# A change to a kernel

A Trainium2 kernel in raw Bass. Each change is traced through the code before it is run; then its result is given, and at the end why.

## The inputs

From the reference program:

~~~python
D_MODEL = 2048
BATCH = 1
SEQ = 256
DEPTH = 2
N_A = DEPTH // 2
N_B = DEPTH - N_A
DIFF_HEADS = 16
DIFF_HEAD_DIM = D_MODEL // DIFF_HEADS // 2
DIFF_V_DIM = 2 * DIFF_HEAD_DIM
SB_HEADS = 16
SB_HEAD_DIM = D_MODEL // SB_HEADS
D_FF = -(-8 * D_MODEL // (3 * 256)) * 256
N_BUCKETS = 32
MAX_DISTANCE = 128
Q_BLOCK = 128
RMS_EPS = 1e-5
kernel_name = "yoco_diff_stickbreaking_trunk"
_drawn_inputs = setup_inputs
def setup_inputs(seed: int = 0) -> dict:
    key = jax.random.key(seed)
    ks = jax.random.split(key, 20)
    D, F = D_MODEL, D_FF
    f32 = jnp.float32
    def w(k, shape, fan_in):
        return jax.random.normal(k, shape, f32) * (fan_in ** -0.5)
    def gain(k, shape):
        return 1.0 + 0.02 * jax.random.normal(k, shape, f32)
    return {
        "x": jax.random.normal(ks[0], (BATCH, SEQ, D), f32),
        "rel_bias": 0.5 * jax.random.normal(ks[1], (N_BUCKETS, DIFF_HEADS), f32),
        "attn_norm_g": gain(ks[2], (DEPTH, D)),
        "ffn_norm_g": gain(ks[3], (DEPTH, D)),
        "diff_w_qkv": w(ks[4], (N_A, D, 3 * D), D),
        "diff_w_o": w(ks[5], (N_A, D, D), D),
        "diff_lambda_q1": 0.1 * jax.random.normal(ks[6], (N_A, DIFF_HEAD_DIM), f32),
        "diff_lambda_k1": 0.1 * jax.random.normal(ks[7], (N_A, DIFF_HEAD_DIM), f32),
        "diff_lambda_q2": 0.1 * jax.random.normal(ks[8], (N_A, DIFF_HEAD_DIM), f32),
        "diff_lambda_k2": 0.1 * jax.random.normal(ks[9], (N_A, DIFF_HEAD_DIM), f32),
        "diff_subln_g": gain(ks[10], (N_A, DIFF_V_DIM)),
        "kv_norm_g": gain(ks[11], (D,)),
        "sb_w_kv": w(ks[12], (D, 2 * D), D),
        "sb_w_q": w(ks[13], (N_B, D, D), D),
        "sb_w_o": w(ks[14], (N_B, D, D), D),
        "ffn_w_gate": w(ks[15], (DEPTH, D, F), D),
        "ffn_w_up": w(ks[16], (DEPTH, D, F), D),
        "ffn_w_down": w(ks[17], (DEPTH, F, D), F),
        "final_norm_g": gain(ks[18], (D,)),
    }
def setup_inputs(seed=0):
    import zlib
    import numpy as np
    out = dict(_drawn_inputs(seed))
    spreads = {}
    factors = {'ffn_norm_g': 3.427,
     'diff_lambda_q1': 2.866,
     'diff_lambda_k2': 8.0,
     'diff_subln_g': 3.328,
     'kv_norm_g': 18.65,
     'final_norm_g': 8.072}
    for name, (base, spread) in spreads.items():
        noise = np.random.default_rng([zlib.crc32(name.encode()), seed]).standard_normal(out[name].shape)
        drawn = base * np.exp(spread * noise) if base else spread * noise
        out[name] = __import__('jax').numpy.asarray(drawn.astype(out[name].dtype))
    for name, factor in factors.items():
        out[name] = (out[name] * factor).astype(out[name].dtype)
    return out
~~~

## The kernel

This version passes the check below. Parts that the changes do not touch are left out, as marked.

~~~python
from collections import namedtuple
from contextlib import ExitStack
import numpy as np
import concourse.bass as bass
from concourse import mybir
F32 = mybir.dt.float32
F32R = mybir.dt.float32r
ALU = mybir.AluOpType
ACT = mybir.ActivationFunctionType
P = 128
D = 2048
S = 256
DEPTH = 2
HEADS = 16
HALF_DIM = 64
D_FF = 5632
EPS = 1e-5
LAMBDA_INIT = 0.2
N_BUCKETS, MAX_DISTANCE = 32, 128
MASKED = -1e30
LN_EXP = "natural_log_exp_and_others"
XT = D // P
CHUNKS = (16, 16, 12)
assert sum(CHUNKS) * P == D_FF
FULL, SHORT = 16, 12
HEAD_UNITS = 3 * HEADS
O_BASE = HEAD_UNITS
# ... lines 28 to 35 left out
FULL_PER_LAYER = UNITS_PER_LAYER - XT
SLOTS = 4
TOK = S // P
Unit = namedtuple("Unit", "n slot lap")
def unit(base, per_group, g, off):
    return Unit(base + per_group * g + off, off % SLOTS,
                base // SLOTS + per_group // SLOTS * g + off // SLOTS)
def wait(eng, sem, value):
    if not (isinstance(value, int) and value <= 0):
        eng.wait_ge(sem, value)
def stand_alone(eng):
    eng.nop(nofuse=True)
def for_groups(eng, n, body, peel_first=False, peel_last=False):
    lo, hi = (1 if peel_first else 0), (n - 1 if peel_last else n)
    if peel_first:
        body(0)
    if hi > lo:
        with eng.Fori(lo, hi) as g:
            body(g)
    if peel_last:
        body(n - 1)
# ... lines 57 to 59 left out
X_HEADS = [0, 0]
# ... lines 61 to 63 left out
for _l in range(DEPTH):
    _x += HEADS
    X_HEADS[_l] = _x
    _x += XT
    X_O[_l] = _x
    for _i, _c in enumerate(CHUNKS):
        _x += _c
        X_ACT[_l][_i] = _x
# ... lines 72 to 77 stand in the diff
    ctx = ExitStack()
    with ctx:
        def sb(name, shape, dt=F32):
            return ctx.enter_context(nc.sbuf_tensor(name, shape, dt))
        def sem(name):
            return ctx.enter_context(nc.semaphore(name))
        raw = sb("raw", [P, SLOTS, FULL * P])
        w_hi = sb("w_hi", [P, 4, FULL * P // 2], F32R)
        w_lo = sb("w_lo", [P, 4, FULL * P // 2], F32R)
        xa = sb("xa", [P, XT, 2 * S], F32R)
        xb = sb("xb", [P, XT, 2 * S], F32R)
        xc = sb("xc", [P, XT, 2 * S], F32R)
        h = sb("h", [P, XT, S])
        tmp = sb("tmp", [P, 2, S])
# ... lines 92 to 97 stand in the diff
        ones = sb("ones", [P, P])
        neg_tri = sb("neg_tri", [P, P])
        neg_ones = sb("neg_ones", [P, P])
        gain = sb("gain", [P, N_GAINS])
        gain_sub = sb("gain_sub", [P, 1])
        eps = sb("eps", [P, 1])
        lam_in = sb("lam_in", [P, 4, HALF_DIM])
        lam_s = sb("lam_s", [P, 8])
        bias = sb("bias", [P, 2, S])
# ... lines 107 to 123 left out
        bank = [ctx.enter_context(nc.psum_tensor(f"bank{i}", [P, 512], F32)) for i in range(SLOTS)]
        ps_s = [ctx.enter_context(nc.psum_tensor(f"ps_s{i}", [P, 512], F32)) for i in range(2)]
        ps_x = ctx.enter_context(nc.psum_tensor("ps_x", [P, 512], F32))
        ps_y = ctx.enter_context(nc.psum_tensor("ps_y", [P, 512], F32))
        all_banks = [bank[0], ps_y, ps_x] + ps_s + bank[1:]
        landed = [sem(f"landed{i}") for i in range(SLOTS)]
        x_landed = [sem(f"x_landed{i}") for i in range(4)]
        consts_landed = sem("consts_landed")
        rows_landed = sem("rows_landed")
# ... lines 133 to 144 stand in the diff
        tmp_ready = sem("tmp_ready")
        summed = sem("summed")
        took = sem("took")
        x_hi = sem("x_hi")
        x_lo = sem("x_lo")
        sq_ready = sem("sq_ready")
        ssq_added = sem("ssq_added")
# ... lines 152 to 157 stand in the diff
        exp_ready = sem("exp_ready")
        dve_chain = sem("dve_chain")
        bias_chain = sem("bias_chain")
# ... lines 161 to 171 left out
        o_normed = sem("o_normed")
        lam_sums = sem("lam_sums")
        lam_exps = sem("lam_exps")
# ... lines 175 to 181 stand in the diff
        stick_exp = sem("stick_exp")
        stick_masked = sem("stick_masked")
        silu_ready = sem("silu_ready")
# ... lines 185 to 191 left out
        def x_tile(buf, t):
            if isinstance(t, int):
                return buf[:, t, 0:S], buf[:, t, S:2 * S]
            return (buf[:, bass.ds(t, 1), 0:S].rearrange("p a s -> p (a s)"),
                    buf[:, bass.ds(t, 1), S:2 * S].rearrange("p a s -> p (a s)"))
        def h_tile(t):
            return h[:, t, :] if isinstance(t, int) else h[:, bass.ds(t, 1), :].rearrange("p a s -> p (a s)")
        def g_col(base, t):
            return gain[:, base + t:base + t + 1] if isinstance(t, int) else gain[:, bass.ds(base + t, 1)]
        def feeds(layer, section):
            if section == "o":
                return [(xa, G_FFN[layer])]
            return [(xa, G_ATTN[1]), (xb, G_KV)] if layer == 0 else []
        block = ctx.enter_context(nc.Block())
        @block.sync
        def _(sp):
            x_fourth = D // 4
            for c in range(4):
# ... lines 210 to 215 left out
                if c == 2:
                    sp.dma_start(raw[:, 0, :], w_full[0]).then_inc(landed[0], 16)
            sp.dma_start(sc[0:N_BUCKETS, 0, 0:HEADS], rel_bias).then_inc(rows_landed, 16)
            sp.dma_start(onehot, bucket_rows).then_inc(rows_landed, 16)
            def load(u, row, src):
                wait(sp, lo_ready, 2 * (u.n - SLOTS) + 2)
                width = FULL * P if src is w_full else SHORT * P
                sp.dma_start(raw[:, u.slot, 0:width], src[row]).then_inc(landed[u.slot], 16)
            def load_bias(head, b):
                wait(sp, max_ready, 2 * (head - 1))
                rows = bass.AP(tensor=bias_rows.tensor, offset=head * 3 * P, ap=[[1, P], [1, S]])
                sp.dma_start(bias[:, b, :], rows).then_inc(bias_landed[b], 16)
            def head_group(g):
                for j in range(4):
                    for r in range(3):
# ... lines 231 to 236 stand in the diff
                        sp.wait_ge(rows_copied, 1)
                        sp.dma_start(bias_rows, rows_sb).then_inc(rows_stored, 16)
                        sp.wait_ge(rows_stored, 16)
                    load_bias(4 * g + j, j % 2)
            for_groups(sp, HEADS // 4, head_group, peel_first=True)
# ... lines 242 to 252 left out
            for b in range(4):
                for t in range(TOK):
                    sp.wait_ge(y_copied, TOK * b + t + 1)
                    sp.dma_start(out[t * P:(t + 1) * P, b * 512:(b + 1) * 512],
                                 raw[:, t, b * 512:(b + 1) * 512]).then_inc(out_stored, 16)
            sp.wait_ge(out_stored, 16 * 4 * TOK)
        @block.tensor
        def _(pe):
            mm = nc.tensor.matmul
            def tile_products(b, u, i, kt, x_buf, n_half, first, last):
                s, o = i // n_half, i % n_half * P
                k = half(u, s)
                mm(bank[b][:, :], w_hi[:, k, o:o + P], x_buf[:, kt, :], start=first, stop=False)
# ... lines 266 to 272 stand in the diff
                    if per_tile:
                        pe.wait_ge(x_lo, x_count - per_tile * (n_tiles - 1 - kt))
                    elif kt == 0:
                        pe.wait_ge(x_lo, x_count - 1)
                    elif kt == n_tiles - 1:
                        pe.wait_ge(x_lo, x_count)
                    last = tile_products(u.slot, u, kt, kt, x_buf, pe_half, kt == 0, kt == n_tiles - 1)
# ... lines 280 to 286 stand in the diff
            def turn_v(i, layer):
                n = HEADS * layer + i
                pe.wait_ge(took, UNITS_PER_LAYER * layer + 3 * i + 3)
                if layer == 0:
                    wait(pe, o_copied, i)
                else:
                    wait(pe, x_lo, X_DOWN0 + i)
                for t in range(TOK):
                    last = nc.tensor.transpose(ps_y[:, t * P:(t + 1) * P], v_t[:, t * P:(t + 1) * P], ident[:, :])
                last.then_inc(v_turned, 1)
# ... lines 297 to 305 left out
            def attention0(r, i):
                new = not isinstance(i, int) or i < HEADS
                prev = not isinstance(i, int) or 1 <= i <= HEADS
                prev2 = not isinstance(i, int) or i >= 2
                if r == 0:
                    if prev:
                        turn_v(i - 1, 0)
                    if prev2:
                        pe.wait_ge(o_squared, i - 1)
                        wait(pe, a_copied, i - 1)
                        mm(ps_x[:, 0:S], ones[:, :], o_sq[:, :], start=True, stop=True).then_inc(o_ss, 1)
# ... lines 317 to 323 stand in the diff
                elif r == 2:
                    if prev:
# ... lines 326 to 331 stand in the diff
                            mm(ps_s[m][:, 0:P], q_t[rows, 0:P], k_t[rows, 0:P], start=True, stop=True)
                            last = mm(ps_s[m][:, P:3 * P], q_t[rows, P:S], k_t[rows, :], start=True, stop=True,
                                      skip_group_check=True)
                            last.then_inc(scores_full, 1)
            def attention1(r, i):
                new = not isinstance(i, int) or i < HEADS
                prev = not isinstance(i, int) or 1 <= i <= HEADS
# ... lines 339 to 356 left out
            for t in range(XT):
                if t % 4 == 0:
                    pe.wait_ge(x_landed[t // 4], 16)
                for k in range(TOK):
                    last = nc.tensor.transpose(all_banks[t // 2][:, (t % 2 * TOK + k) * P:(t % 2 * TOK + k + 1) * P],
# ... lines 362 to 368 left out
            for layer in range(DEPTH):
                base = layer * UNITS_PER_LAYER
                attention = attention0 if layer == 0 else attention1
                def head_group(g):
                    for j in range(4):
                        i = 4 * g + j
                        for r in range(3):
                            kv = layer == 1 and r > 0
                            first = isinstance(g, int) and j == 0 and r == 0
                            products(unit(base, 12, g, 3 * j + r), xb if kv else xa, FULL,
# ... lines 379 to 381 left out
                            attention(r, i)
                for_groups(pe, HEADS // 4, head_group, peel_first=True)
                heads_out = xb if layer == 0 else xc
                for a in range(4):
# ... lines 386 to 394 stand in the diff
                        for n in range(4):
                            if kt == 0:
                                pe.wait_ge(summed, u.n + n - SLOTS + 1)
# ... lines 398 to 405 stand in the diff
                with pe.Fori(1, XT // SLOTS) as g:
                    o_group(g)
                for c, tiles in enumerate(CHUNKS):
                    def gu_group(g):
                        for j in range(SLOTS):
                            first = c == 0 and isinstance(g, int) and j == 0
                            products(unit(base + GU_BASE[c], SLOTS, g, j), xa, FULL, X_O[layer], int(first))
# ... lines 413 to 420 left out
            for t in range(XT):
                b = t // 4 % 4
                pe.wait_ge(y_made, t + 1)
                for k in range(TOK):
                    dst = (bank + ps_s + [ps_x, ps_y])[4 * k + b]
                    if t % 4 == 0 and k == 1 and b == 2:
                        pe.wait_ge(rs_ready, 5)
                    last = nc.tensor.transpose(dst[:, t % 4 * P:(t % 4 + 1) * P], h[:, t, k * P:(k + 1) * P],
# ... lines 429 to 432 left out
        def _(act):
            f = nc.scalar.activation
            def split(u, tiles):
                w = tiles // 2 * P
                for s in range(2):
                    if s == 0:
                        act.wait_ge(landed[u.slot], 16 * u.lap + 16)
                    wait(act, used, 2 * u.n + s - 3)
                    f(w_hi[:, half(u, s), 0:w], raw[:, u.slot, s * w:(s + 1) * w], ACT.Copy).then_inc(hi_ready, 1)
            def read_out(u, full=None):
                act.wait_ge(used, 2 * u.n + 2 if full is None else full)
                wait(act, summed, u.n - 1)
                f(tmp[:, u.slot % 2, :], bank[u.slot][:, S:2 * S], ACT.Copy).then_inc(tmp_ready, 1)
            def feed(n, dst, count):
                for d, (buf, g) in enumerate(dst):
                    stand_alone(act)
                    f(x_tile(buf, n)[0], h_tile(n), ACT.Copy, scale=g_col(g, n)).then_inc(x_hi, 1)
            def square(n, done):
# ... lines 451 to 468 stand in the diff
                prev2 = not isinstance(i, int) or i >= 2
                if r == 0:
                    if prev:
                        act.wait_ge(v_turned, i)
                        wait(act, o_full, i - 1)
                        f(v_tok[:, :], ps_y[:, 0:S], ACT.Copy).then_inc(v_copied, 1)
                    if prev2:
                        act.wait_ge(o_ss, i - 1)
                        wait(act, o_normed, i - 2)
                        f(o_sq[:, :], ps_x[:, 0:S], ACT.Ln, bias=eps[:, 0:1], scale=1.0 / P).then_inc(o_ln, 1)
                        act.wait_ge(o_ln, i - 1)
                        f(o_rs[:, :], o_sq[:, :], ACT.Exp, scale=-0.5).then_inc(o_rs_ready, 1)
# ... lines 481 to 484 left out
                elif r == 2:
# ... lines 486 to 489 left out
                    if new:
                        for m in range(2):
                            act.wait_ge(max_ready, 2 * i + m + 1)
                            for q, cols in enumerate((slice(0, P), slice(P, 3 * P))):
                                c = 2 * m + q
                                last = f(sc[:, m, cols], sc[:, m, cols], ACT.Exp, bias=small[:, c:c + 1],
                                         accum_out=small[:, 4 + c:5 + c])
                            last.then_inc(exp_ready, 1)
            def attention1(r, i):
# ... lines 499 to 506 left out
                elif r == 2:
                    if prev:
                        act.wait_ge(o_full, HEADS + i)
                        stand_alone(act)
                        f(x_tile(xc, i - 1)[0], ps_y[:, 0:S], ACT.Copy).then_inc(x_hi, 1)
                    if new:
                        act.wait_ge(scores_full, 2 * HEADS + i + 1)
                        wait(act, cum_full, i)
                        f(sc[:, 1, :], ps_s[0][:, 0:3 * P], ACT.Abs).then_inc(sp_parts, 1)
                        act.wait_ge(sp_parts, 3 * i + 1)
                        f(sc[:, 1, :], sc[:, 1, :], ACT.Exp, scale=-1.0).then_inc(sp_parts, 1)
                        act.wait_ge(sp_parts, 3 * i + 2)
                        f(sc[:, 1, :], sc[:, 1, :], ACT.Ln, bias=1.0).then_inc(sp_parts, 1)
            nc.scalar.preload_act_table_set(LN_EXP)
            act.wait_ge(consts_landed, 32)
# ... lines 522 to 533 stand in the diff
                base = layer * UNITS_PER_LAYER
                attention = attention0 if layer == 0 else attention1
                if layer > 0:
                    nc.scalar.preload_act_table_set(LN_EXP)
                def head_group(g):
                    for j in range(4):
                        for r in range(3):
# ... lines 541 to 569 stand in the diff
                                      2 * layer + 1)
                for c, tiles in enumerate(CHUNKS):
                    last_chunk = c == len(CHUNKS) - 1
                    n_groups = 2 * tiles // SLOTS
                    pairs = base // UNITS_PER_LAYER * sum(CHUNKS) + sum(CHUNKS[:c])
                    def gu_group(g):
                        for j in range(SLOTS):
# ... lines 577 to 583 stand in the diff
                            pair = 2 * g + j // 2
                            if j % 2 == 0:
                                f(gate_silu[:, :], gate[:, :], ACT.Silu).then_inc(silu_ready, 1)
                            else:
                                stand_alone(act)
                                f(x_tile(xc, pair)[0], hidden[:, :], ACT.Copy).then_inc(x_hi, 1)
                    for_groups(act, n_groups, gu_group, peel_first=c == 0, peel_last=last_chunk)
                    norm = 2 * layer + 2 if last_chunk else None
                    n_down = XT // SLOTS
                    def down_group(g):
                        for j in range(SLOTS):
                            if not last_chunk:
                                nxt = FULL
                            elif last_two(g, n_down, j):
                                nxt = 0 if layer == DEPTH - 1 else FULL
                            else:
                                nxt = SHORT
                            residual_unit(unit(base + DOWN_BASE[c], SLOTS, g, j), SLOTS * g + j, nxt,
# ... lines 602 to 608 stand in the diff
                for k in range(TOK):
                    f(raw[:, k, b * 512:(b + 1) * 512], spare[4 * k + b][:, :], ACT.Copy).then_inc(y_copied, 1)
        @block.vector
        def _(dve):
            v = nc.vector
            def split(u, tiles):
                w = tiles // 2 * P
                for s in range(2):
                    dve.wait_ge(hi_ready, 2 * u.n + s + 1)
                    k = half(u, s)
                    v.tensor_tensor(w_lo[:, k, 0:w], raw[:, u.slot, s * w:(s + 1) * w],
                                    w_hi[:, k, 0:w].bitcast(F32), ALU.subtract).then_inc(lo_ready, 1)
            def read_out(u):
                dve.wait_ge(tmp_ready, u.n + 1)
# ... lines 623 to 628 stand in the diff
                    dve.wait_ge(x_hi, count + d + 1)
                    v.scalar_tensor_tensor(lo, h_tile(n), g_col(g, n), hi.bitcast(F32),
                                           ALU.mult, ALU.subtract).then_inc(x_lo, 1)
            def attention0(r, i, b=0, lap=0):
                new = not isinstance(i, int) or i < HEADS
                prev = not isinstance(i, int) or 1 <= i <= HEADS
                prev2 = not isinstance(i, int) or i >= 2
                if r == 0 and prev:
# ... lines 637 to 642 left out
                    for q, cols in enumerate((slice(0, P), slice(P, 3 * P))):
                        last = v.tensor_scalar(sc[:, 1, cols], sc[:, 1, cols], small[:, 12 + q:13 + q], None, ALU.mult)
                    last.then_inc(dve_chain, 1)
                    dve.wait_ge(dve_chain, 3 * (i - 1) + 3)
                    for q, cols in enumerate((slice(0, P), slice(P, 3 * P))):
                        last = v.scalar_tensor_tensor(sc[:, 0, cols], sc[:, 0, cols], small[:, 8 + q:9 + q],
                                                      sc[:, 1, cols], ALU.mult, ALU.add)
                    last.then_inc(a_ready, 1)
                elif r == 1:
# ... lines 652 to 655 left out
                    if prev2:
                        hi, lo = x_tile(xb, i - 2)
# ... lines 658 to 667 left out
            def biased_scores(i, b, lap):
# ... lines 669 to 672 left out
                for m in range(2):
# ... lines 674 to 677 left out
                    last = v.tensor_tensor_reduce(sc[:, m, P:3 * P], ps_s[m][:, P:3 * P], rev[:, :], 1.0, MASKED,
# ... lines 679 to 683 left out
            def attention1(r, i, b=0, lap=0):
                new = not isinstance(i, int) or i < HEADS
                prev = not isinstance(i, int) or 1 <= i <= HEADS
                if r == 2:
                    if prev:
                        hi, lo = x_tile(xc, i - 1)
                        dve.wait_ge(x_hi, X_DOWN0 + i)
                        v.tensor_tensor(lo, ps_y[:, 0:S], hi.bitcast(F32), ALU.subtract).then_inc(x_lo, 1)
                    if new:
                        dve.wait_ge(sp_parts, 3 * i + 3)
                        v.scalar_tensor_tensor(sc[:, 0, :], ps_s[0][:, 0:3 * P], 0.0, sc[:, 1, :],
                                               ALU.max, ALU.add).then_inc(sp_ready, 1)
            v.memset(sc[N_BUCKETS:N_BUCKETS + 1, 0, 0:HEADS], MASKED).then_inc(rel_made, 1)
            dve.wait_ge(consts_landed, 32)
# ... lines 698 to 713 stand in the diff
            v.tensor_tensor(lam_s[:, 4:5], lam_s[:, 3:4], lam_s[:, 2:3], ALU.subtract).then_inc(lam_made, 1)
            dve.wait_ge(lam_made, 1)
            v.tensor_scalar(lam_s[:, 5:6], lam_s[:, 4:5], -LAMBDA_INIT, None, ALU.add).then_inc(lam_made, 1)
            dve.wait_ge(lam_made, 2)
            dve.wait_ge(sub_made, 1)
            for layer in range(DEPTH):
                base = layer * UNITS_PER_LAYER
                attention = attention0 if layer == 0 else attention1
                def head_group(g):
# ... lines 723 to 747 stand in the diff
                                      X_HEADS[layer] + SLOTS * g + j)
                for c, tiles in enumerate(CHUNKS):
                    last_chunk = c == len(CHUNKS) - 1
                    n_groups = 2 * tiles // SLOTS
                    pairs = layer * sum(CHUNKS) + sum(CHUNKS[:c])
                    x_before = X_ACT[layer][c] - tiles
# ... lines 754 to 759 stand in the diff
                            if j % 2 == 1:
# ... lines 761 to 767 stand in the diff
                        for j in range(SLOTS):
                            if not last_chunk:
                                nxt = FULL
                            elif last_two(g, n_down, j):
                                nxt = 0 if layer == DEPTH - 1 else FULL
                            else:
                                nxt = SHORT
                            n = SLOTS * g + j
# ... lines 776 to 781 stand in the diff
                                       ALU.mult, ALU.mult).then_inc(y_made, 1)
        @block.gpsimd
        def _(pool):
            p = nc.gpsimd
# ... lines 786 to 799 stand in the diff
                p.tensor_tensor(ssq[:, :], ssq[:, :], sq[:, :], ALU.add).then_inc(ssq_added, 1)
# ... lines 801 to 809 stand in the diff
                    pool.wait_ge(o_rs_ready, i - 1)
                    p.tensor_tensor(o_rs[:, :], o_raw[:, :], o_rs[:, :], ALU.mult).then_inc(o_normed, 1)
            def diagonals(buf):
# ... lines 813 to 825 left out
            for layer in range(DEPTH):
                base = layer * UNITS_PER_LAYER
                attention = attention0 if layer == 0 else attention1
                def head_group(g):
                    for j in range(4):
                        i = 4 * g + j
                        for r in range(3):
# ... lines 833 to 841 left out
                            p.tensor_tensor((q_t, k_t, v_t)[r][:, :], total[:, u.slot % 2, :],
                                            (rs_q if r == 0 else rs)[:, :], ALU.mult).then_inc(took, 1)
                            attention(r, i)
                for_groups(pool, HEADS // 4, head_group, peel_first=True)
                for r in range(3):
                    attention(r, HEADS)
                if layer == 0:
                    attention(0, HEADS + 1)
                def residual_unit(u, n, count):
                    pool.wait_ge(summed, u.n + 1)
                    p.tensor_tensor(h_tile(n), h_tile(n), total[:, u.slot % 2, :], ALU.add).then_inc(took, 1)
                    if count is not None:
                        add_square(count)
# ... lines 855 to 861 stand in the diff
                    def gu_group(g):
                        for j in range(SLOTS):
                            u = unit(base + GU_BASE[c], SLOTS, g, j)
                            if c == 0 and isinstance(g, int) and j == 0:
                                clear_squares(2 * layer + 1)
                                pool.wait_ge(rs_ready, 2 * layer + 2)
                            pair = 2 * g + j // 2
                            pool.wait_ge(summed, u.n + 1)
                            if j % 2 == 0:
                                p.tensor_tensor(gate[:, :], total[:, u.slot % 2, :], rs[:, :], ALU.mult)\
                                 .then_inc(took, 1)
# ... lines 873 to 875 left out
                            else:
                                pool.wait_ge(w_ready, pairs + pair + 1)
                                pool.wait_ge(x_lo, X_ACT[layer][c] - tiles + pair)
                                p.tensor_tensor(hidden[:, :], total[:, u.slot % 2, :], gate_w[:, :], ALU.mult)\
                                 .then_inc(took, 1)
                    for_groups(pool, 2 * tiles // SLOTS, gu_group, peel_first=c == 0)
                    def down_group(g):
# ... lines 883 to 889 stand in the diff
    exact = N_BUCKETS // 2
    n = np.arange(3 * P - (P - 1))
# ... lines 892 to 898 left out
def weight_units(inputs):
# ... lines 900 to 902 left out
    full = np.empty((DEPTH * FULL_PER_LAYER, P, FULL * P), np.float32)
    short = np.empty((DEPTH * XT, P, SHORT * P), np.float32)
    for layer in range(DEPTH):
# ... lines 906 to 934 left out
def kernel(**inputs):
# ... lines 936 to 938 left out
    full, short = weight_units(inputs)
# ... lines 940 to 960 left out
~~~

## The check

Each version is built for the chip and then run in the instruction-level simulator with its race detector on. The run must end, and the outputs must be finite and agree with the reference within bounds. A version can fail by a data race, a semaphore race, a deadlock, NaN or inf, wrong values, a read of memory that it has not written, or a refusal by the build. The simulator fills memory that was never written with NaN and refuses most reads of bytes that still belong to an earlier tile.

## Change 1, to the kernel above

~~~diff
--- before.py
+++ after.py
@@ -72,6 +72,7 @@
     if _l == 0:
         _x += 2 * XT
 X_DOWN0 = X_ACT[0][2] + 2 * XT
+NORM_STEPS = 3
 G_ATTN, G_FFN, G_KV, G_FINAL, G_SUBLN = (0, 16), (32, 48), 64, 80, 96
 N_GAINS = 97
 def trunk(nc, w_full, w_short, x, gains, lambdas, rel_bias, bucket_rows, bias_rows, out):
@@ -92,6 +93,9 @@
         total = sb("total", [P, 2, S])
         rs = sb("rs", [P, S])
         rs_q = sb("rs_q", [P, S])
+        mean_sq = sb("mean_sq", [P, S])
+        token_sq = sb("token_sq", [P, TOK, 4])
+        token_ss = sb("token_ss", [P, TOK])
         ssq = sb("ssq", [P, S])
         sq = sb("sq", [P, S])
         ident = sb("ident", [P, P])
@@ -133,12 +137,16 @@
         rows_stored = sem("rows_stored")
         bias_landed = [sem(f"bias_landed{i}") for i in range(2)]
         out_stored = sem("out_stored")
+        eps_made = sem("eps_made")
         consts_made = sem("consts_made")
         rel_made = sem("rel_made")
         rows_full = sem("rows_full")
         rows_copied = sem("rows_copied")
         turned_in = sem("turned_in")
         h_made = sem("h_made")
+        token_squared = sem("token_squared")
+        token_summed = sem("token_summed")
+        ssq_placed = sem("ssq_placed")
         hi_ready = sem("hi_ready")
         lo_ready = sem("lo_ready")
         used = sem("used")
@@ -152,6 +160,9 @@
         ssq_zeroed = sem("ssq_zeroed")
         norm_full = sem("norm_full")
         norm_ln = sem("norm_ln")
+        rs_rough = sem("rs_rough")
+        norm_chain = sem("norm_chain")
+        rs_refined = sem("rs_refined")
         rs_ready = sem("rs_ready")
         scores_full = sem("scores_full")
         max_ready = sem("max_ready")
@@ -175,7 +186,6 @@
         lam_made = sem("lam_made")
         sub_made = sem("sub_made")
         sp_parts = sem("sp_parts")
-        act_chain = sem("act_chain")
         sp_ready = sem("sp_ready")
         sp_masked = sem("sp_masked")
         cum_full = sem("cum_full")
@@ -231,6 +241,7 @@
                         u = unit(0, 12, g, 3 * j + r)
                         if isinstance(g, int) and u.n in (2, 3):
                             wait(sp, turned_in, XT // 2)
+                            wait(sp, token_squared, 4 * TOK)
                         if not (isinstance(g, int) and u.n == 0):
                             load(u, u.n, w_full)
                     if isinstance(g, int) and j == 0:
@@ -266,7 +277,10 @@
                 return mm(bank[b][:, 0:S], w_lo[:, k, o:o + P], x_buf[:, kt, 0:S], start=False, stop=last)
             def products(u, x_buf, n_tiles, x_count, per_tile=0):
                 pe_half = n_tiles // 2
-                wait(pe, summed, u.n - SLOTS + 1)
+                if isinstance(u.n, int) and u.n < SLOTS:
+                    pe.wait_ge(h_made, all_banks.index(bank[u.slot]) + 1)
+                else:
+                    wait(pe, summed, u.n - SLOTS + 1)
                 for kt in range(n_tiles):
                     if kt % pe_half == 0:
                         wait(pe, lo_ready, 2 * u.n + kt // pe_half + 1)
@@ -280,7 +294,11 @@
                     if kt % pe_half == pe_half - 1:
                         last.then_inc(used, 1)
             def norm_sum(n):
-                pe.wait_ge(ssq_added, XT * (n + 1))
+                if n == 0:
+                    pe.wait_ge(ssq_placed, TOK)
+                    pe.wait_ge(h_made, 3)
+                else:
+                    pe.wait_ge(ssq_added, XT * n)
                 wait(pe, o_ln, HEADS if n >= 1 else 0)
                 wait(pe, rs_ready, n)
                 mm(ps_x[:, 0:S], ones[:, :], ssq[:, :], start=True, stop=True).then_inc(norm_full, 1)
@@ -317,7 +335,7 @@
                 elif r == 1 and prev:
                     pe.wait_ge(a_ready, i)
                     wait(pe, o_ln, i - 1)
-                    wait(pe, norm_ln, 1)
+                    wait(pe, rs_ready, 1)
                     for b in range(3):
                         last = nc.tensor.transpose(ps_x[:, b * P:(b + 1) * P], sc[:, 0, b * P:(b + 1) * P], ident[:, :])
                     last.then_inc(a_turned, 1)
@@ -326,6 +344,8 @@
                         weigh_v(i - 1, 0)
                     if new:
                         pe.wait_ge(took, 3 * i + 2)
+                        if isinstance(i, int) and i == 0:
+                            pe.wait_ge(h_made, 5)
                         wait(pe, max_ready, 2 * i)
                         for m in range(2):
                             rows = slice(m * HALF_DIM, (m + 1) * HALF_DIM)
@@ -386,9 +406,6 @@
                     u = unit(base + O_BASE, SLOTS, 0, a)
                     for kk in range(4):
                         kt = 4 * a + kk
-                        if kt == XT - 1:
-                            if layer == 0:
-                                attention(0, HEADS + 1)
                         wait(pe, x_lo, X_HEADS[layer] - XT + kt + 1)
                         if kk % 2 == 0:
                             pe.wait_ge(lo_ready, 2 * u.n + kk // 2 + 1)
@@ -398,8 +415,10 @@
                             last = tile_products(n, u, 4 * kk + n, kt, heads_out, 8, kt == 0, kt == XT - 1)
                         if kk % 2 == 1:
                             last.then_inc(used, 1)
-                    if a < 3:
-                        attention(a, HEADS)
+                        if kt in (3, 5, 9):
+                            attention((3, 5, 9).index(kt), HEADS)
+                        elif kt == 12 and layer == 0:
+                            attention(0, HEADS + 1)
                 def o_group(g):
                     for j in range(SLOTS):
                         products(unit(base + O_BASE, SLOTS, g, j), heads_out, FULL, X_HEADS[layer])
@@ -451,18 +470,11 @@
                 wait(act, ssq_added, done)
                 stand_alone(act)
                 f(sq[:, :], h_tile(n), ACT.Square).then_inc(sq_ready, 1)
-            def norm_scale(n, q_scale):
+            def norm_scale(n):
                 act.wait_ge(norm_full, n + 1)
-                f(ssq_ln, ps_x[:, 0:S], ACT.Ln, bias=eps[:, 0:1], scale=1.0 / D).then_inc(norm_ln, 1)
+                f(rs[:, :], ps_x[:, 0:S], ACT.Ln, bias=eps[:, 0:1], scale=1.0 / D).then_inc(norm_ln, 1)
                 act.wait_ge(norm_ln, n + 1)
-                f(rs[:, :], ssq_ln, ACT.Exp, scale=-0.5).then_inc(act_chain, 1)
-                act.wait_ge(act_chain, chain_next())
-                f(rs_q[:, :], rs[:, :], ACT.Copy, scale=q_scale).then_inc(rs_ready, 1)
-            ssq_ln = rs_q[:, :]
-            chain = [0]
-            def chain_next():
-                chain[0] += 1
-                return chain[0]
+                f(rs[:, :], rs[:, :], ACT.Exp, scale=-0.5).then_inc(rs_rough, 1)
             def attention0(r, i):
                 new = not isinstance(i, int) or i < HEADS
                 prev = not isinstance(i, int) or 1 <= i <= HEADS
@@ -522,12 +534,17 @@
             act.wait_ge(lam_sums, 2)
             f(lam_s[:, 2:4], lam_s[:, 0:2], ACT.Exp).then_inc(lam_exps, 1)
             f(gain_sub[:, 0:1], gain[:, G_SUBLN:G_SUBLN + 1], ACT.Copy, scale=1.0 - LAMBDA_INIT).then_inc(sub_made, 1)
-            act.wait_ge(ssq_zeroed, 1)
+            act.wait_ge(eps_made, 1)
             for t in range(XT):
-                act.wait_ge(h_made, t // 2 + 1)
-                feed(t, [(xa, G_ATTN[0])], t)
-                square(t, t)
-                if t == 7:
+                if t % 4 == 0:
+                    act.wait_ge(x_landed[t // 4], 16)
+                    for k in range(TOK):
+                        f(xb[:, t // 2 + k, :], raw[:, 2 + k, t * P:(t + 4) * P], ACT.Square,
+                          accum_out=token_sq[:, k, t // 4:t // 4 + 1]).then_inc(token_squared, 1)
+                act.wait_ge(turned_in, t // 2 + 1)
+                f(x_tile(xa, t)[0], all_banks[t // 2][:, t % 2 * S:(t % 2 + 1) * S], ACT.Copy,
+                  scale=g_col(G_ATTN[0], t)).then_inc(x_hi, 1)
+                if t == 11:
                     split(unit(0, SLOTS, 0, 0), FULL)
             split(unit(0, SLOTS, 0, 1), FULL)
             for layer in range(DEPTH):
@@ -541,29 +558,36 @@
                             off = 3 * j + r
                             read_out(unit(base, 12, g, off))
                             if isinstance(g, int) and off == 0:
-                                norm_scale(2 * layer, (HALF_DIM if layer == 0 else P) ** -0.5)
+                                norm_scale(2 * layer)
                             split(unit(base, 12, g, off + 2), FULL)
                             attention(r, 4 * g + j)
                 for_groups(act, HEADS // 4, head_group, peel_first=True)
-                def residual_unit(u, n, next_tiles, dst, norm, full=None, other=None):
-                    read_out(u, full)
-                    if other is not None and n == 0:
-                        split(other, FULL)
+                def finish(u, n, dst, norm):
+                    act.wait_ge(took, u.n + 1)
+                    feed(n, dst, 0)
+                    square(n, XT * (norm - 1) + n)
+                def residual_unit(u, n, next_tiles, dst, norm):
+                    read_out(u)
                     if next_tiles:
                         split(Unit(u.n + 2, (u.slot + 2) % SLOTS, u.lap + (u.slot + 2) // SLOTS), next_tiles)
                     if norm is not None:
-                        act.wait_ge(took, u.n + 1)
-                        feed(n, dst, 0)
-                        square(n, XT * norm + n)
-                for a in range(3):
-                    split(unit(base + O_BASE, SLOTS, 0, a + 2), FULL)
-                    attention(a, HEADS)
+                        finish(u, n, dst, norm)
+                split(unit(base + O_BASE, SLOTS, 0, 2), FULL)
+                attention(0, HEADS)
+                attention(1, HEADS)
+                split(unit(base + O_BASE, SLOTS, 0, 3), FULL)
+                attention(2, HEADS)
+                split(unit(base + O_BASE, SLOTS, 1, 0), FULL)
                 if layer == 0:
                     attention(0, HEADS + 1)
                     attention(1, HEADS + 1)
-                for n in range(4):
-                    residual_unit(unit(base + O_BASE, SLOTS, 0, n), n, 0, feeds(layer, "o"), 2 * layer + 1,
-                                  2 * (base + O_BASE) + 2 * SLOTS, unit(base + O_BASE, SLOTS, 1, 1))
+                for n in range(SLOTS + 1):
+                    if n < SLOTS:
+                        read_out(unit(base + O_BASE, SLOTS, 0, n), 2 * (base + O_BASE) + 2 * SLOTS)
+                    if n == 0:
+                        split(unit(base + O_BASE, SLOTS, 1, 1), FULL)
+                    else:
+                        finish(unit(base + O_BASE, SLOTS, 0, n - 1), n - 1, feeds(layer, "o"), 2 * layer + 1)
                 with act.Fori(1, XT // SLOTS) as g:
                     for j in range(SLOTS):
                         residual_unit(unit(base + O_BASE, SLOTS, g, j), SLOTS * g + j, FULL, feeds(layer, "o"),
@@ -577,7 +601,7 @@
                             u = unit(base + GU_BASE[c], SLOTS, g, j)
                             read_out(u)
                             if c == 0 and isinstance(g, int) and g == 0 and j == 0:
-                                norm_scale(2 * layer + 1, 1.0)
+                                norm_scale(2 * layer + 1)
                             split(unit(base + GU_BASE[c], SLOTS, g, j + 2),
                                   SHORT if last_chunk and last_two(g, n_groups, j) else FULL)
                             act.wait_ge(took, u.n + 1)
@@ -602,7 +626,7 @@
                                           feeds(layer, "down"), norm)
                     for_groups(act, n_down, down_group, peel_last=last_chunk)
             nc.scalar.preload_act_table_set(LN_EXP)
-            norm_scale(4, 1.0)
+            norm_scale(4)
             spare = (bank + ps_s + [ps_x, ps_y])
             for b in range(4):
                 act.wait_ge(y_turned, b + 1)
@@ -623,6 +647,23 @@
                 wait(dve, took, u.n - 1)
                 v.tensor_tensor(total[:, u.slot % 2, :], bank[u.slot][:, 0:S], tmp[:, u.slot % 2, :],
                                 ALU.add).then_inc(summed, 1)
+            def norm_scale(n, q_scale=None):
+                steps = NORM_STEPS * n
+                dve.wait_ge(norm_ln, n + 1)
+                v.tensor_scalar(mean_sq[:, :], ps_x[:, 0:S], 1.0 / D, EPS, ALU.mult, ALU.add).then_inc(norm_chain, 1)
+                dve.wait_ge(rs_rough, n + 1)
+                wait(dve, norm_chain, steps + 1)
+                v.scalar_tensor_tensor(mean_sq[:, :], mean_sq[:, :], -0.5, rs[:, :], ALU.mult, ALU.mult)\
+                 .then_inc(norm_chain, 1)
+                dve.wait_ge(norm_chain, steps + 2)
+                v.tensor_tensor(mean_sq[:, :], mean_sq[:, :], rs[:, :], ALU.mult).then_inc(norm_chain, 1)
+                dve.wait_ge(norm_chain, steps + 3)
+                last = v.scalar_tensor_tensor(rs[:, :], mean_sq[:, :], 1.5, rs[:, :], ALU.add, ALU.mult)
+                if q_scale is not None:
+                    last.then_inc(rs_refined, 1)
+                    dve.wait_ge(rs_refined, n // 2 + 1)
+                    last = v.tensor_scalar(rs_q[:, :], rs[:, :], q_scale, None, ALU.mult)
+                last.then_inc(rs_ready, 1)
             def feed(n, dst, count):
                 for d, (buf, g) in enumerate(dst):
                     hi, lo = x_tile(buf, n)
@@ -698,16 +739,25 @@
             for m in range(2):
                 v.tensor_tensor_reduce(lam_in[:, 2 * m, :], lam_in[:, 2 * m, :], lam_in[:, 2 * m + 1, :], 1.0, 0.0,
                                        ALU.mult, ALU.add, lam_s[:, m:m + 1]).then_inc(lam_sums, 1)
-            for t in range(XT // 2):
+            def keep_pair(t):
                 dve.wait_ge(turned_in, t + 1)
                 v.tensor_copy(h[:, 2 * t:2 * t + 2, :].rearrange("p a s -> p (a s)"), all_banks[t][:, :])\
                  .then_inc(h_made, 1)
-                for n in (2 * t, 2 * t + 1):
-                    dve.wait_ge(h_made, t + 1)
-                    feed(n, [(xa, G_ATTN[0])], n)
+            for t in range(XT):
+                dve.wait_ge(x_hi, t // 2 * 2 + 2)
+                hi, lo = x_tile(xa, t)
+                v.scalar_tensor_tensor(lo, all_banks[t // 2][:, t % 2 * S:(t % 2 + 1) * S], g_col(G_ATTN[0], t),
+                                       hi.bitcast(F32), ALU.mult, ALU.subtract).then_inc(x_lo, 1)
+                if t % 4 == 1 and t < 12:
+                    keep_pair(t // 4)
+                if t == 11:
+                    split(unit(0, SLOTS, 0, 0), FULL)
+            dve.wait_ge(token_squared, 4 * TOK)
+            v.tensor_reduce(token_ss[:, :], token_sq[:, :, :], mybir.AxisListType.X, ALU.add).then_inc(token_summed, 1)
+            for t in range(3, XT // 2):
+                keep_pair(t)
                 if t == 3:
-                    split(unit(0, SLOTS, 0, 0), FULL)
-            split(unit(0, SLOTS, 0, 1), FULL)
+                    split(unit(0, SLOTS, 0, 1), FULL)
             dve.wait_ge(rows_full, 1)
             v.tensor_copy(rows_sb, ps_y[0:HEADS, 0:3 * P]).then_inc(rows_copied, 1)
             dve.wait_ge(lam_exps, 1)
@@ -723,25 +773,32 @@
                     for j in range(4):
                         for r in range(3):
                             read_out(unit(base, 12, g, 3 * j + r))
+                            if isinstance(g, int) and j == 0 and r == 0:
+                                norm_scale(2 * layer, (HALF_DIM if layer == 0 else P) ** -0.5)
                             split(unit(base, 12, g, 3 * j + r + 2), FULL)
                             attention(r, 4 * g + j, j % 2, 2 * g + j // 2)
                 for_groups(dve, HEADS // 4, head_group, peel_first=True)
-                def residual_unit(u, n, next_tiles, dst, count, other=None):
+                def residual_unit(u, n, next_tiles, dst, count):
                     read_out(u)
-                    if other is not None and n == 0:
-                        split(other, FULL)
                     if next_tiles:
                         split(Unit(u.n + 2, (u.slot + 2) % SLOTS, 0), next_tiles)
                     feed(n, dst, count)
-                for a in range(3):
-                    split(unit(base + O_BASE, SLOTS, 0, a + 2), FULL)
-                    attention(a, HEADS)
+                split(unit(base + O_BASE, SLOTS, 0, 2), FULL)
+                attention(0, HEADS)
+                attention(1, HEADS)
+                split(unit(base + O_BASE, SLOTS, 0, 3), FULL)
+                attention(2, HEADS)
+                split(unit(base + O_BASE, SLOTS, 1, 0), FULL)
                 if layer == 0:
                     attention(0, HEADS + 1)
                     attention(1, HEADS + 1)
-                for n in range(4):
-                    residual_unit(unit(base + O_BASE, SLOTS, 0, n), n, 0, feeds(layer, "o"), X_HEADS[layer] + n,
-                                  unit(base + O_BASE, SLOTS, 1, 1))
+                for n in range(SLOTS + 1):
+                    if n < SLOTS:
+                        read_out(unit(base + O_BASE, SLOTS, 0, n))
+                    if n == 0:
+                        split(unit(base + O_BASE, SLOTS, 1, 1), FULL)
+                    else:
+                        feed(n - 1, feeds(layer, "o"), X_HEADS[layer] + n - 1)
                 with dve.Fori(1, XT // SLOTS) as g:
                     for j in range(SLOTS):
                         residual_unit(unit(base + O_BASE, SLOTS, g, j), SLOTS * g + j, FULL, feeds(layer, "o"),
@@ -754,6 +811,8 @@
                     def gu_group(g):
                         for j in range(SLOTS):
                             read_out(unit(base + GU_BASE[c], SLOTS, g, j))
+                            if c == 0 and isinstance(g, int) and g == 0 and j == 0:
+                                norm_scale(2 * layer + 1)
                             split(unit(base + GU_BASE[c], SLOTS, g, j + 2),
                                   SHORT if last_chunk and last_two(g, n_groups, j) else FULL)
                             pair = 2 * g + j // 2
@@ -761,7 +820,7 @@
                                 hi, lo = x_tile(xc, pair)
                                 dve.wait_ge(x_hi, x_before + pair + 1)
                                 v.tensor_tensor(lo, hidden[:, :], hi.bitcast(F32), ALU.subtract).then_inc(x_lo, 1)
-                    for_groups(dve, n_groups, gu_group, peel_last=last_chunk)
+                    for_groups(dve, n_groups, gu_group, peel_first=c == 0, peel_last=last_chunk)
                     n_down = XT // SLOTS
                     dst = feeds(layer, "down") if last_chunk else []
                     def down_group(g):
@@ -776,6 +835,7 @@
                             residual_unit(unit(base + DOWN_BASE[c], SLOTS, g, j), n, nxt, dst,
                                           X_ACT[layer][c] + 2 * n)
                     for_groups(dve, n_down, down_group, peel_last=last_chunk)
+            norm_scale(4)
             dve.wait_ge(rs_ready, 5)
             for t in range(XT):
                 v.scalar_tensor_tensor(h[:, t, :], h[:, t, :], gain[:, G_FINAL + t:G_FINAL + t + 1], rs[:, :],
@@ -786,14 +846,12 @@
             p.memset(ident[:, :], 0.0).then_inc(pool_chain, 1)
             p.memset(ones[:, :], 1.0)
             p.memset(neg_ones[:, :], -1.0).then_inc(pool_chain, 1)
-            p.memset(eps[:, :], EPS)
+            p.memset(eps[:, :], EPS).then_inc(eps_made, 1)
             pool.wait_ge(pool_chain, 2)
             p.affine_select(out=ident[:, :], in_=ident[:, :], compare_op=ALU.not_equal, fill=1.0, base=0,
                             pattern=[[-1, P]], channel_multiplier=1)
             p.affine_select(out=neg_tri[:, :], in_=neg_ones[:, :], compare_op=ALU.is_ge, fill=0.0, base=0,
                             pattern=[[-1, P]], channel_multiplier=1).then_inc(consts_made, 1)
-            p.memset(ssq[:, :], 0.0).then_inc(ssq_zeroed, 1)
-            pool.wait_ge(ssq_zeroed, 1)
             def add_square(count):
                 pool.wait_ge(sq_ready, count)
                 wait(pool, ssq_added, count - 1)
@@ -801,9 +859,12 @@
             def clear_squares(norm):
                 pool.wait_ge(norm_full, norm + 1)
                 p.memset(ssq[:, :], 0.0).then_inc(ssq_zeroed, 1)
-                pool.wait_ge(ssq_zeroed, norm + 2)
-            for t in range(XT):
-                add_square(t + 1)
+                pool.wait_ge(ssq_zeroed, norm + 1)
+            pool.wait_ge(consts_made, 1)
+            pool.wait_ge(token_summed, 1)
+            for k in range(TOK):
+                p.tensor_scalar(ssq[:, k * P:(k + 1) * P], ident[:, :], token_ss[:, k:k + 1], None, ALU.mult)\
+                 .then_inc(ssq_placed, 1)
             def attention0(r, i):
                 prev2 = not isinstance(i, int) or i >= 2
                 if r == 0 and prev2:
@@ -855,7 +916,7 @@
                 def o_group(g):
                     for j in range(SLOTS):
                         n = SLOTS * g + j
-                        residual_unit(unit(base + O_BASE, SLOTS, g, j), n, XT * (2 * layer + 1) + n + 1)
+                        residual_unit(unit(base + O_BASE, SLOTS, g, j), n, XT * 2 * layer + n + 1)
                 for_groups(pool, XT // SLOTS, o_group)
                 for c, tiles in enumerate(CHUNKS):
                     pairs = layer * sum(CHUNKS) + sum(CHUNKS[:c])
@@ -883,7 +944,7 @@
                         for j in range(SLOTS):
                             n = SLOTS * g + j
                             residual_unit(unit(base + DOWN_BASE[c], SLOTS, g, j), n,
-                                          XT * (2 * layer + 2) + n + 1 if c == len(CHUNKS) - 1 else None)
+                                          XT * (2 * layer + 1) + n + 1 if c == len(CHUNKS) - 1 else None)
                     for_groups(pool, XT // SLOTS, down_group)
 def bucket_rows_by_shape():
     rows = np.zeros((N_BUCKETS + 1, 3 * P), np.float32)
~~~

### Trace

1. Hunks in order.
   - `NORM_STEPS = 3`; SBUF `mean_sq`, `token_sq`, `token_ss`; seven semaphores added, `act_chain` removed.
   - SP: units 2 and 3 also wait `token_squared`.
   - PE: `products` waits `h_made` for units 0..3; `norm_sum` waits `ssq_placed`/`h_made` or `XT * n`; attention writes to `ps_x` and `ps_s` get new waits; tail attention moves to kt 3, 5, 9, 12.
   - ACT: `norm_scale` becomes Ln then Exp in `rs`; the prologue squares raw tokens into `xb` and feeds `xa` from PSUM; O-projection splits and finishes are reordered.
   - DVE: new `norm_scale`; prologue lo parts read PSUM; `keep_pair`; O tail reordered; gate/up peels its first group.
   - Pool: no initial clear or squares; diagonal placement into `ssq`; counts shifted.

2. Raw token squares. `act.wait_ge(x_landed[t // 4], 16)` precedes reads of `raw[:, 2 + k, t * P:(t + 4) * P]`, 512 columns. At t = 0, 4, 8, 12 the junk goes to `xb` rows 0/1, 2/3, 4/5, 6/7, width 2*S = 512, so shapes agree. The accumulator columns are `token_sq[:, k, 0..3]`, all eight written. Could unit 2 overwrite raw slot 2 too early? `wait(sp, token_squared, 4 * TOK)` asks 8, and 4 × 2 increments give 8. Later DVE writes to `xb` lo halves follow the DVE wait on the same 8.

3. Prologue PSUM sharing. ACT reads `all_banks[t // 2]` after `turned_in` t//2+1. Can DVE read that bank at the same time, a collision under the Trainium skill's PSUM page? For t = 0 DVE waits `x_hi` 2, for t = 4 it waits 6, for t = 15 it waits 16: both ACT reads of the bank have ended. `keep_pair(0)`, `(1)`, `(2)` follow t = 1, 5, 9, and 3..7 follow t = 15, so each copy is behind its bank's ACT reads too. The lo instruction has one PSUM tensor input and SBUF for the other, which the engine allows.

4. First overwrites of these banks. The order is bank0, ps_y, ps_x, ps_s0, ps_s1, bank1, bank2, bank3. Units 0..3 wait `h_made` 1, 6, 7, 8. `norm_sum(0)` writes `ps_x`, index 2, after `h_made` 3; the lo reads for t = 4, 5 are earlier on DVE. Scores for head 0 use indices 3 and 4 and wait 5. The bucket-row product into `ps_y` has its wait in left-out lines; nothing printed shows it depends on the changed order.

5. Prologue progress. ACT splits unit 0 after t = 11, and DVE splits it after its own t = 11, needing `x_hi` 12 and `hi_ready` 1, 2, all given earlier by ACT. ACT splits unit 1 after the loop and DVE after `keep_pair(3)`. SP loads unit 1 before it waits for `rows_copied`, and DVE reaches `rows_copied` needing only units 0 and 1. No cycle.

6. First norm sum. DVE waits `token_squared` 8, then reduces [P, 2, 4] to [P, 2]. Pool waits `consts_made` and `token_summed`, then writes both 128-column halves of `ssq` as `ident` times a per-partition scalar. `ssq` is therefore fully written without the removed memset. The ones product gives each column its token's sum, in the column order k*P + token that `h` has. `eps` is covered by `eps_made`, which replaces the removed `ssq_zeroed` wait.

7. Counts of squares. Layer 0 O gives 1..16, down 17..32, layer 1 O 33..48, down 49..64. `norm_sum` asks 16, 32, 48, 64. ACT's `XT * (norm - 1) + n` for norms 1..4 gives 0.., 16.., 32.., 48... `clear_squares(norm)` is printed for norms 1 and 3, and waits `norm + 1`; the matching clears for 0 and 2 lie in left-out lines, whose number in the former counting (`norm + 2` after one initial clear) fits one per norm.

8. New `norm_scale`. ACT's Ln increments `norm_ln`, then Exp rewrites `rs` and increments `rs_rough`. DVE reads `ps_x` only after `norm_ln`, so the two bank reads do not overlap. The Vector page of the Trainium skill warns that the DRAIN after every DVE op does not protect a same-engine read after write; here each step waits `norm_chain` 3n+1, 3n+2, 3n+3, and `rs_q` waits `rs_refined` 1 for n = 0 and 2 for n = 2. The value is rs·(1.5 − 0.5·m·rs²), a correct Newton step. `rs_ready` rises once per norm to 5; DVE itself waits 5 before the final scaling.

9. Can `ps_x` or `rs` be overwritten during refinement? Layer 0's transposes now wait `rs_ready` 1, `norm_sum(n)` waits `rs_ready` n, and the final transposes into `ps_x` wait 5. ACT's Ln for norm 1 overwrites `rs` after `norm_full` 2, which follows Pool's squares and hence all 48 multiplications. For later norms the same chain through `ssq_added` holds. Layer 1's attention takes q and k that are scaled by refined `rs`.

10. Does the DVE wait inside the first head unit stall the others? ACT runs `read_out(0)` then its `norm_scale(0)`; PE has units 0 and 1 already split; Pool places `ssq` before its loop. Gate/up: DVE now peels c = 0, so `g == 0` is seen as an int and norms 1 and 3 run once each.

11. O projection in layer 0, with base unit O = 48. ACT split O+2 needs `used` 97 and 98, given at kt 1 and 3. Attention 0 is issued by PE after kt 3, attention 1 after kt 5. Split O+3 needs 99 (kt 5) and 100 (kt 7). Attention 2 follows kt 9, whose weights O+2 are ready. Split O+4 needs 101 (kt 9) and 102 (kt 11). PE's last round follows kt 12, using O+3, already split. kt 14 needs head 14's lo from DVE's `attention(1, 16)`, kt 15 head 15's from `attention(1, 17)`; both come after PE work already issued. Layer 1 gives head 15 at round 2, behind kt 9, in time for kt 15.

12. O tail. ACT and DVE go read 0, split O+5, read 1, finish/feed 0, read 2, finish/feed 1, up to 4. `read_out(2)` needs unit 0 summed and, on DVE, `took` of unit 0. Pool's square for unit 0 needs ACT's finish 0, which needs only `took` of unit 0. Middle and last trips repeat this. The Fori at g = 1 splits O+6 first, matching O+4 and O+5 already done.

13. Operand forms. `token_ss[:, k:k + 1]` is a [P, 1] scalar in SBUF for Pool. The reduce is along the free axis in float32, which VectorE does. `all_banks.index` is a Python lookup over handles. Growth is about 1 KiB per partition plus 40 bytes; the total cannot be formed, and semaphores stay below the 256 on the core, of which some are reserved.

14. Forecast: no printed line leads to a failure. The riskiest new access is PE overwriting the prologue banks, closed by `pe.wait_ge(h_made, all_banks.index(bank[u.slot]) + 1)`. Residual doubt rests on left-out aliases of scratch and on builder checks of the new calls.

Verdict before the run: it passes the check (chance of passing: 80 in 100).

### Result

The version passed the check.

## Why change 1 passed

A near version failed with a data race:

~~~text
PsumBankConflict: PSUM bank conflict (core 0): DVE READ(bank0) and the earlier Activation READ(bank0) both use PSUM bank 0, partitions 0-31, and nothing orders them: the earlier instruction is Activation instruction #6 and engine DVE is only synchronized with Activation instructions through #5.
Prior Instruction I-6433 : ACT Activation wait:S[turned_in]>=1 out=[dt.float32r@xa_set+512:[[8192, 128], [1, 256]]] in=[dt.float32@bank0_set+256:[[512, 128], [1, 256]], 0, dt.float32@gain_set+1:[[97, 128], [1, 1]], 0] func=ActivationFunctionType.Copy  update:S[x_hi]++1
[cut]
~~~

From that version to this one:

~~~diff
--- before.py
+++ after.py
@@ -650,5 +650,5 @@
             def norm_scale(n, q_scale=None):
                 steps = NORM_STEPS * n
-                dve.wait_ge(norm_full, n + 1)
+                dve.wait_ge(norm_ln, n + 1)
                 v.tensor_scalar(mean_sq[:, :], ps_x[:, 0:S], 1.0 / D, EPS, ALU.mult, ALU.add).then_inc(norm_chain, 1)
                 dve.wait_ge(rs_rough, n + 1)
@@ -745,5 +745,5 @@
                  .then_inc(h_made, 1)
             for t in range(XT):
-                dve.wait_ge(x_hi, t + 1)
+                dve.wait_ge(x_hi, t // 2 * 2 + 2)
                 hi, lo = x_tile(xa, t)
                 v.scalar_tensor_tensor(lo, all_banks[t // 2][:, t % 2 * S:(t % 2 + 1) * S], g_col(G_ATTN[0], t),
~~~

The easiest place to break is a PSUM bank that ACT and DVE both read. In the prologue ACT writes two `xa` hi tiles from each bank, and DVE reads the same bank for the lo parts. `dve.wait_ge(x_hi, t // 2 * 2 + 2)` makes DVE wait for both ACT reads: t = 0 and t = 1 each wait for 2, and t = 15 waits for 16.

The near version waited `t + 1`. At t = 0 that is met by ACT's first read of `bank0`. ACT's second read, `bank0_set+256` (I-6433), is still unordered with DVE's read, which is the pair the message names. The two columns differ, but the bank and partitions are the same. The rule stands in the PSUM page of the Trainium skill and in the message: two engines may not be in one bank and quadrant at once, reads against reads included.

The other changed line has the same shape. With `norm_full`, DVE's `tensor_scalar` on `ps_x` could overlap ACT's Ln on `ps_x`. With `norm_ln` it starts after Ln has completed. The message does not reach that pair, so its failure alone is not run.

PE's reuse of the banks is held by `pe.wait_ge(h_made, all_banks.index(bank[u.slot]) + 1)`: 1, 6, 7 and 8 for units 0 to 3.

On a chip. No chip run of this version is shown, and a pass in the simulator leaves that open.

The trace in hindsight. The forecast was right. Steps 3 and 8 decided it: step 3 asks about the bank collision and closes it with the paired `x_hi` waits, and step 8 closes `ps_x` with `norm_ln`. These are the two lines in which the near version differs. Step 14 puts the greatest risk on PE's overwrites instead, which are also ordered. Step 4 (the bucket-row product into `ps_y`) and step 7 (the clears for norms 0 and 2) rest on left-out lines, and step 13 leaves the space total open; the pass settles these for the build and the simulator.

To carry over. When a change lets a second engine read a PSUM bank directly, check that its wait covers every access the first engine makes to that bank that nothing else orders against the read, reads of other columns included, not just the one that produces its own operand.
